# A change to a kernel

A Trainium2 kernel in raw Bass. Each change is traced through the code before it is run; then its result is given, and at the end why.

## The inputs

From the reference program:

~~~python
D_MODEL = 1024
BATCH = 1
SEQ = 512
DEPTH = 2
HEAD_DIM = 64
A_HEADS = 4
A_PATTERNS = ((128, 1), (512, 4), (2048, 16))
B_HEADS = 4
B_Q_RANK = 384
B_KV_RANK = 256
B_NOPE = 64
B_ROPE = 32
B_V = 64
C_Q_HEADS = 8
C_KV_HEADS = 2
GRID_W = 64
ROPE_THETA = 10000.0
REL_BUCKETS = 32
REL_MAX_DIST = 1024
D_FF = 4 * D_MODEL
Q_BLOCK = 128
EPS = 1e-6
NEG_BIG = -1e30
ALPHA = (2 * DEPTH) ** 0.25
BETA = (8 * DEPTH) ** -0.25
ADA_INIT = 0.1
A_W = A_HEADS * HEAD_DIM
IN_SIZES = (A_W, A_W, A_W,
            B_Q_RANK, B_KV_RANK, B_ROPE,
            C_Q_HEADS * HEAD_DIM, C_KV_HEADS * HEAD_DIM, C_KV_HEADS * HEAD_DIM)
IN_COLS = sum(IN_SIZES)
IN_SPLITS = tuple(int(v) for v in np.cumsum(IN_SIZES)[:-1])
MIX_OUT = A_W + B_HEADS * B_V + C_Q_HEADS * HEAD_DIM
kernel_name = 'hybrid_dilated_mla_axialgqa_encoder'
_drawn_inputs = setup_inputs
def setup_inputs(seed: int = 0) -> dict:
    key = jax.random.key(seed)
    ks = jax.random.split(key, 20)
    f32 = jnp.float32
    nrm = lambda k, shape, s: jax.random.normal(k, shape, f32) * s
    gain = lambda k, shape: 1.0 + 0.01 * jax.random.normal(k, shape, f32)
    return {
        'x': nrm(ks[0], (BATCH, SEQ, D_MODEL), 1.0),
        'c': nrm(ks[1], (BATCH, D_MODEL), 1.0),
        'w_ada': nrm(ks[2], (DEPTH, D_MODEL, 6 * D_MODEL), ADA_INIT * D_MODEL ** -0.5),
        'b_ada': nrm(ks[3], (DEPTH, 6 * D_MODEL), 0.01),
        'w_in': nrm(ks[4], (DEPTH, D_MODEL, IN_COLS), D_MODEL ** -0.5),
        'mla_q_norm': gain(ks[5], (DEPTH, B_Q_RANK)),
        'mla_w_uq': nrm(ks[6], (DEPTH, B_Q_RANK, B_HEADS * (B_NOPE + B_ROPE)), B_Q_RANK ** -0.5),
        'mla_kv_norm': gain(ks[7], (DEPTH, B_KV_RANK)),
        'mla_w_ukv': nrm(ks[8], (DEPTH, B_KV_RANK, B_HEADS * (B_NOPE + B_V)), B_KV_RANK ** -0.5),
        'gqa_q_norm': gain(ks[9], (DEPTH, HEAD_DIM)),
        'gqa_k_norm': gain(ks[10], (DEPTH, HEAD_DIM)),
        'rel_bias': nrm(ks[11], (REL_BUCKETS, A_HEADS), 0.5),
        'w_o': nrm(ks[12], (DEPTH, MIX_OUT, D_MODEL), BETA * MIX_OUT ** -0.5),
        'ln1_g': gain(ks[13], (DEPTH, D_MODEL)),
        'ln1_b': nrm(ks[14], (DEPTH, D_MODEL), 0.01),
        'w1': nrm(ks[15], (DEPTH, D_MODEL, D_FF), D_MODEL ** -0.5),
        'w2': nrm(ks[16], (DEPTH, D_FF, D_MODEL), BETA * D_FF ** -0.5),
        'ln2_g': gain(ks[17], (DEPTH, D_MODEL)),
        'ln2_b': nrm(ks[18], (DEPTH, D_MODEL), 0.01),
    }
def setup_inputs(seed=0):
    import zlib
    import numpy as np
    out = dict(_drawn_inputs(seed))
    spreads = {}
    factors = {'b_ada': 4.586,
     'mla_q_norm': 8.0,
     'mla_w_uq': 2.759,
     'mla_kv_norm': 8.0,
     'gqa_q_norm': 8.0,
     'gqa_k_norm': 8.0,
     'rel_bias': 3.589,
     'ln1_g': 3.778,
     'ln1_b': 3.781,
     'ln2_g': 3.9,
     'ln2_b': 3.82}
    for name, (base, spread) in spreads.items():
        noise = np.random.default_rng([zlib.crc32(name.encode()), seed]).standard_normal(out[name].shape)
        drawn = base * np.exp(spread * noise) if base else spread * noise
        out[name] = __import__('jax').numpy.asarray(drawn.astype(out[name].dtype))
    for name, factor in factors.items():
        out[name] = (out[name] * factor).astype(out[name].dtype)
    return out
~~~

## The kernel

This version passes the check below. Parts that the changes do not touch are left out, as marked.

~~~python
import concourse.bass as bass
from concourse import mybir
from contextlib import ExitStack
import numpy as np
D = 1024
S = 512
DEPTH = 2
P = 128
KT = D // P
TT = S // P
HD = 64
FF = 4 * D
GROUPS = FF // 512
# ... lines 14 to 18 left out
RING = 8
CHUNKS = [("w_in", 1440, 384), ("w_in", 1824, 384), ("w_in", 768, 384), ("w_in", 1152, 288),
          ("w_in", 512, 256), ("w_in", 0, 512), ("w_o", 0, 512), ("w_o", 512, 512)]
C_QA, C_QKV, B_CQ, B_CKV, A_V, A_QK, WO0, WO1 = range(8)
WO_ORDER = [4, 5, 6, 7, 0, 1, 2, 3]
PRE = 8 * len(CHUNKS)
SLABS = PRE + 16 * GROUPS
# ... lines 26 to 36 left out
JOB = {name: i for i, (name, _, _) in enumerate(JOBS)}
READY = {"lnp": 8, "lnq": 8, "tc": 4, "tk": 4, "tkv": 3, "uq": 4, "uk": 2, "bv": 4, "lnr": 8, "lns": 8}
A_PRE = sum(a for _, a, _ in JOBS)
D_PRE = sum(d for _, _, d in JOBS)
A_LAYER = A_PRE + 4 * (GROUPS - 1) + LATE + AHEAD
D_LAYER = D_PRE + 8 * (GROUPS - 1)
D_LAST = D_LAYER - 8
B_LAYER = sum(READY.values())
HEADS = [("C", h) for h in range(8)] + [("A", h) for h in range(4)] + [("B", h) for h in range(4)]
NH = len(HEADS)
# ... lines 47 to 59 stand in the diff
    return NOW + gm if gm < LATE else NBLK - AHEAD + gm - LATE if l < DEPTH - 1 and gm < LATE + AHEAD else None
def a_before(name):
    return sum(a for _, a, _ in JOBS[:JOB[name]])
def d_before(name):
    return sum(d for _, _, d in JOBS[:JOB[name]])
def ready_before(name):
    return sum(READY.get(n, 0) for n, _, _ in JOBS[:JOB[name]])
def trunk(nc, t_in, out, scratch):
    F32, F32R = mybir.dt.float32, mybir.dt.float32r
    ALU, ACT, AX = mybir.AluOpType, mybir.ActivationFunctionType, mybir.AxisListType
    with ExitStack() as ctx:
        usable = nc.sbuf_usable_end - nc.sbuf_base - 1024
        ctx.enter_context(nc.sbuf_tensor("arena", [P, usable // 4], F32))
# ... lines 73 to 88 left out
        smax = keep("smax", [P, 4, 4])
# ... lines 90 to 93 left out
        hT_hi = keep("hT_hi", [P, KT, S], F32R)
        hT_lo = keep("hT_lo", [P, KT, S], F32R)
        raw_at = cursor[0]
        slab_raw = keep("slab_raw", [P, RING, 512])
        slab_lo = nc.alloc_sbuf_tensor_at("slab_lo", [P, RING, 512], F32R, offset=raw_at)
        slab_hi = keep("slab_hi", [P, RING, 512], F32R)
# ... lines 100 to 105 left out
        ident = keep("ident", [P, P])
# ... lines 107 to 110 left out
        tmp = keep("tmp", [P, 2, S])
        colpack = keep("colpack", [P, 37])
        msq = keep("msq", [P, TT, 16])
        rms = keep("rms", [P, TT, 16])
        mone = keep("mone", [P, 8])
        line_up(1024)
        u0 = cursor[0]
        def over(name, shape, at, dt=F32):
            n = int(np.prod(shape[1:])) * 4
            assert u0 + at + n <= nc.sbuf_usable_end, (name, u0 + at + n, nc.sbuf_usable_end)
            return nc.alloc_sbuf_tensor_at(name, list(shape), dt, offset=u0 + at)
# ... lines 122 to 125 left out
        kB = over("kB", [P, 4, S], 26624)
        vA = over("vA", [P, TT, 256], 34816)
        vB = over("vB", [P, TT, 256], 38912)
        vC = over("vC", [P, TT, 128], 43008)
        q_hi = over("q_hi", [P, 2, S], 45056, F32R)
        q_lo = over("q_lo", [P, 2, S], 49152, F32R)
        k_hi = over("k_hi", [P, 2, S], 53248, F32R)
# ... lines 133 to 140 stand in the diff
        cst = over("cst", [P, TT, 640], 18432)
        rt1 = over("rt1", [P, 640], 28672)
        rt2 = over("rt2", [P, 640], 31232)
        rsq = over("rsq", [P, TT, 640], 45056)
# ... lines 145 to 155 left out
        lnx_g = nc.alloc_sbuf_tensor_at("lnx_g", [P, D], F32, offset=hT_at + 4 * 2 * S)
        lnx_b = nc.alloc_sbuf_tensor_at("lnx_b", [P, D], F32, offset=hT_at + 4 * KT * S + 4 * 2 * S)
# ... lines 158 to 167 left out
        bank = [ctx.enter_context(nc.psum_tensor(f"bank{i}", [P, 512], F32)) for i in range(8)]
# ... lines 169 to 172 left out
        def banks(job):
            name = JOBS[job][0]
            return SETS[name] if name in SETS else LOW if job % 2 else HIGH
# ... lines 176 to 178 left out
            return (ODD, EVEN, ODD) if u == 0 else (EVEN, ODD, EVEN)
        def ln_bank(job, k):
            return banks(JOB[job])[k // 2][:, 256 * (k % 2):256 * (k % 2) + 256]
        def pair_tmp(k):
# ... lines 183 to 190 stand in the diff
            sem, ("c_in", "rel_in", "table_in", "const_in", "x_in", "small_in", "up_in", "ln_in", "lnx_in",
                  "ropec_in"))
        slab_in = [sem(f"slab_in{i}") for i in range(RING)]
        ada_in = [sem(f"ada_in{i}") for i in range(2)]
        band_in = [sem(f"band_in{i}") for i in range(2)]
        band_out, stored = sem("band_out"), sem("stored")
        setup_pool, setup_dve, setup_act, setup_pe = map(sem, ("setup_pool", "setup_dve", "setup_act", "setup_pe"))
        slab_hi_done, slab_lo_done, slab_free = sem("slab_hi_done"), sem("slab_lo_done"), sem("slab_free")
        up_hi_done, up_lo_done = sem("up_hi_done"), sem("up_lo_done")
        ada_half, mod_ready = sem("ada_half"), sem("mod_ready")
        bank_ready, evac_act, evac_dve = sem("bank_ready"), sem("evac_act"), sem("evac_dve")
        aff_ready = sem("aff_ready")
        xhat_ready, xhat_high = sem("xhat_ready"), sem("xhat_high")
        x_ready = sem("x_ready")
        ht_ready = sem("ht_ready")
        csq_done, cms_done, crstd_done, c_roped = map(sem, ("csq_done", "cms_done", "crstd_done", "c_roped"))
        bms_done, brstd_done, kr_roped = sem("bms_done"), sem("brstd_done"), sem("kr_roped")
        wo_tile, ff_tile = sem("wo_tile"), sem("ff_tile")
        out_ready, out_early = sem("out_ready"), sem("out_early")
        cq_scaled, ckv_scaled = sem("cq_scaled"), sem("ckv_scaled")
# ... lines 211 to 219 stand in the diff
        passed = sem("passed")
        f32 = lambda ap: ap.bitcast(F32)
        def wait_apart(engine, semaphore, value):
            engine.wait_ge(semaphore, value)
            if not isinstance(value, int):
                engine.sem_inc(passed, 1)
        MV_MEAN, MV_VAR, MV_RSTD, MV_SHIFT = range(4)
        TWICE = (2, 3, 4, 5)
        def new_kv(i):
            return i == 0 or KV[i] != KV[i - 1]
# ... lines 230 to 245 stand in the diff
            sp.dma_start(c_col[:, 0, :], t_in["c_col"]).then_inc(c_in, 16)
            sp.dma_start(rel[:, :], t_in["rel_bias"]).then_inc(rel_in, 16)
            def ada_load(lay, col, half):
                src = t_in["w_ada"][lay, 512 * half:512 * half + 512, col].rearrange("(k p) n -> p k n", p=P)
                sp.dma_start(ada_w[:, half, :, :], src).then_inc(ada_in[half], 16)
                if half == 0:
                    sp.dma_start(ada_b[0:1, :], t_in["b_ada"][lay, :, col]).then_inc(ada_in[0], 16)
            sp.wait_ge(setup_pool, 1)
            for n in range(2 * AHEAD):
                if n >= 2:
                    sp.wait_ge(ada_half, n - 1)
                ada_load(0, slice(512 * (n // 2), 512 * (n // 2) + 512), n % 2)
                if n == 1:
                    sp.dma_start(onehot[:, :], t_in["onehot"]).then_inc(table_in, 16)
                    sp.dma_start(lncnt[:, :], t_in["lncnt"].broadcast_to([P, 1024])).then_inc(table_in, 16)
                if n == 3:
                    sp.dma_start(X[:, :, :], t_in["x"].rearrange("(t p) d -> p t d", p=P)).then_inc(x_in, 16)
# ... lines 263 to 268 left out
            for l in range(DEPTH):
                for i in range(PRE):
# ... lines 271 to 285 left out
                    for n in ADA_LOADS.get(i, ()):
                        wait_apart(sp, ada_half, l * 2 * NBLK + (2 * AHEAD + n - 1))
                        ada_load(l, slice(512 * (AHEAD + n // 2), 512 * (AHEAD + n // 2) + 512), n % 2)
                    if i == 55:
                        wait_apart(sp, slab_free, l * SLABS + RING + 8 * (A_QK + 1))
                        if l > 0:
                            sp.dma_start(lnx_g[:, :], t_in["ln_rows"][l, 0:1, :].broadcast_to([P, D])
                                         ).then_inc(lnx_in, 16)
                            sp.dma_start(lnx_b[:, :], t_in["ln_rows"][l, 1:2, :].broadcast_to([P, D])
                                         ).then_inc(lnx_in, 16)
                        wait_apart(sp, ada_half, l * 2 * NBLK + 2 * (AHEAD + NOW))
                        for h in range(4):
                            if h >= 2:
                                wait_apart(sp, maxed, l * UNITS + 4 * (7 + h))
# ... lines 300 to 306 stand in the diff
                    for k in range(8):
                        slab(slot + k, t_in["w1"][l, k * P:(k + 1) * P, bass.ds(g * 512, 512)], at + k)
                def w2_slabs(g, at, slot):
                    for j in range(2):
# ... lines 311 to 313 left out
                w1_slabs(0, l * SLABS + PRE + 1, 0)
                def group_slabs(gm, block=None):
                    w1_slabs(gm + 1, l * SLABS + gm * 16 + (PRE + 8 + 1), 0)
                    if block is not None:
                        lay, at, col = block
                        for half in range(2):
                            wait_apart(sp, ada_half, at + half)
# ... lines 321 to 335 left out
            def store(done, n, t, j):
                cols = slice(512 * j, 512 * j + 512)
# ... lines 338 to 348 left out
        def _(pool):
            steps = [0]
            def step(ins):
                ins.then_inc(pool_step, 1)
                steps[0] += 1
                return steps[0]
# ... lines 355 to 362 left out
            def after(n):
                pool.wait_ge(pool_step, n)
            for l in range(DEPTH):
                def affine_part(t, part, gain, shift):
                    j = part % 2
                    xs = X[:, t, 512 * j:512 * j + 512]
                    if part < 2:
                        step(pool.tensor_tensor(xs, xs, gain[:, 512 * j:512 * j + 512], ALU.mult))
                        return
                    after(steps[0])
                    ins = pool.tensor_tensor(xs, xs, shift[:, 512 * j:512 * j + 512], ALU.add)
                    if part == 2:
                        step(ins)
                    else:
                        ins.then_inc(x_ready, 1)
# ... lines 378 to 387 left out
                def normalise(n):
                    for t in range(TT):
# ... lines 390 to 393 left out
                        pool.tensor_scalar(xs, xs, mv[:, t, MV_SHIFT:MV_SHIFT + 1], 1.0, ALU.add, ALU.mult
                                           ).then_inc(xhat_high, 1)
                for t in range(TT):
                    wait_apart(pool, cms_done, l * TT + t + 1)
                    inv_sqrt(rms[:, t, 0:10], msq[:, t, 0:10], 10, crstd_done)
                for n in range(2 * TT):
                    wait_apart(pool, bms_done, l * 8 + n + 1)
                    j = 10 + n // TT
# ... lines 402 to 421 stand in the diff
                pool.wait_ge(ln_in, l * 32 + 32)
                wait_apart(pool, h2_ready, l * 32 + 8)
                for t in range(TT):
                    for part in range(4):
                        affine_part(t, part, lnrow[:, 0, :], lnrow[:, 1, :])
                if l < DEPTH - 1:
                    normalise(1)
            def early_gain(t, j):
                cols = slice(512 * j, 512 * j + 512)
                xs = X[:, t, cols]
                return step(pool.tensor_tensor(xs, xs, lnrow[:, 0, cols], ALU.mult))
            def early_shift(t, j, at):
                cols = slice(512 * j, 512 * j + 512)
                xs = X[:, t, cols]
                after(at)
                pool.tensor_tensor(xs, xs, lnrow[:, 1, cols], ALU.add).then_inc(out_early, 1)
# ... lines 438 to 454 left out
        def _(act):
# ... lines 456 to 466 left out
            for l in range(DEPTH):
# ... lines 468 to 557 left out
                for t in range(TT):
                    act.activation(sq_cq[:, t, :], cq[:, t, :], ACT.Square, scale=RQ ** -0.5,
                                   accum_out=msq[:, t, 10:11]).then_inc(bms_done, 1)
# ... lines 561 to 575 left out
                for b in range(3):
                    act.wait_ge(bank_ready, l * B_LAYER + ready_before("tk") + b + 2)
                    act.activation(cqT_hi[:, b, :], banks(JOB["tk"])[1 + b][:, :], ACT.Copy,
                                   scale=colpack[:, 32 + b:33 + b]).then_inc(bT_hi_done, 1)
# ... lines 580 to 582 left out
                for t in range(TT):
                    act.activation(sq_ckv[:, t, :], ckv[:, t, 0:RKV], ACT.Square, scale=RKV ** -0.5,
                                   accum_out=msq[:, t, 11:12]).then_inc(bms_done, 1)
# ... lines 586 to 595 left out
                for b in range(2):
                    act.wait_ge(bank_ready, l * B_LAYER + ready_before("tkv") + b + 1)
                    act.activation(ckvT_hi[:, b, :], banks(JOB["tkv"])[b][:, :], ACT.Copy,
                                   scale=colpack[:, 35 + b:36 + b]).then_inc(bT_hi_done, 1)
# ... lines 600 to 613 left out
                for b in range(2):
                    act.wait_ge(bank_ready, l * B_LAYER + ready_before("uq") + b + 1)
                    src = banks(JOB["uq"])[b]
                    act.activation(qB[0:64, 2 * b, :], src[0:64, :], ACT.Copy, scale=SC_B)
                    evac(qB[0:64, 2 * b + 1, :], src[64:128, :], scale=SC_B)
                for b in range(2):
                    act.wait_ge(bank_ready, l * B_LAYER + ready_before("uk") + b + 1)
                    src = banks(JOB["uk"])[b]
                    act.activation(kB[0:64, 2 * b, :], src[0:64, :], ACT.Copy)
                    evac(kB[0:64, 2 * b + 1, :], src[64:128, :])
# ... lines 624 to 637 stand in the diff
                    s, qs, at, _ = head_q(i)
                    act.activation(q_hi[at, s, :], qs[at, :], ACT.Copy).then_inc(head_hi, 1)
                act.wait_ge(evac_act, l * A_LAYER + a_before("ad1"))
                prepare_k(0)
                prepare_q(0)
                ada_evac("ad1", 2)
                ada_evac("ad2", 4)
                act.wait_ge(evac_act, l * A_LAYER + a_before("wo0"))
                act.wait_ge(evac_dve, l * D_LAYER + d_before("wo0"))
                for s in range(ATT_STEPS):
                    if s < UNITS:
                        m, _ = HEADS[s // TT]
# ... lines 650 to 688 stand in the diff
                for k in range(8):
                    ln_evac("lns", 1, k)
                R0 = SLABS // RING
                ROUND = (PRE + 8) // RING
                for k in range(4):
                    act.wait_ge(slab_in[k], (l * R0 + (ROUND + 1)) * 16)
                    act.activation(slab_hi[:, k, :], slab_raw[:, k, :], ACT.Copy).then_inc(slab_hi_done, 1)
                act.wait_ge(slab_free, l * SLABS + RING + PRE + 8)
                for f in range(4):
                    if f >= 2:
                        act.wait_ge(h2_ready, l * 32 + f - 1)
                    act.activation(relu[:, f % 2, :], banks(JOB["w1"])[f][:, :], ACT.Relu).then_inc(evac_act, 1)
# ... lines 701 to 737 left out
            def last_norm(t, j):
                cols = slice(512 * j, 512 * j + 512)
# ... lines 740 to 749 left out
        def _(dve):
            steps = [0]
# ... lines 752 to 760 left out
            def ada_piece(k, slot):
                dst = ada_sum[:, slot, :]
# ... lines 763 to 786 left out
            for l in range(DEPTH):
# ... lines 788 to 790 left out
                def step(ins):
                    ins.then_inc(dve_step, 1)
                    steps[0] += 1
# ... lines 794 to 918 left out
                for b in range(2):
                    dve.wait_ge(bank_ready, l * B_LAYER + ready_before("uq") + 2 + b + 1)
                    ins = dve.tensor_tensor(tmp[:, b, :], banks(JOB["uq"])[2 + b][:, :], ropeT[:, b, :], ALU.mult)
                    ins.then_inc(evac_dve, 1)
                dve.wait_ge(evac_dve, l * D_LAYER + d_before("uk"))
                for h in range(4):
# ... lines 925 to 939 stand in the diff
                    dve.wait_ge(head_hi, l * NH + i + 1)
                    dst = q_lo[at, s, :] if to is None else q_hi[to, s, :]
                    dve.tensor_tensor(dst, qs[at, :], f32(q_hi[at, s, :]), ALU.subtract).then_inc(head_ready, 1)
                prepare_k(0)
                prepare_q(0)
                for s in range(ATT_STEPS):
                    if s < UNITS:
                        m, h = HEADS[s // TT]
                        dve.wait_ge(scored, l * UNITS + s + 1)
                        if s >= 4:
                            dve.wait_ge(exped, l * UNITS + s - 3)
                        if m == "A":
                            qt = s % TT
                            if qt == 0:
                                dve.wait_ge(band_in[h % 2], (l * 2 + h // 2 + 1) * 16)
                            wait_apart(dve, transposed, l * UNITS + s - 3)
                            dve.tensor_tensor_reduce(prob[:, s % 4, :], bank[s % 3][:, :],
                                                     bands[h % 2][:, 384 - P * qt:896 - P * qt], -1.0, 3.0e38,
                                                     ALU.add, ALU.min, smax[:, s % 4, 0:1]).then_inc(maxed, 1)
# ... lines 959 to 993 stand in the diff
                                      ).then_inc(evac_dve, 1)
                    gated[0] += 1
                    return l * D_LAYER + gated[0]
                def add_to_x(n, t, j, at):
                    xs = X[:, t, 512 * j:512 * j + 512]
                    dve.wait_ge(evac_dve, at)
                    if n == 0:
                        step(dve.scalar_tensor_tensor(out=xs, in0=xs, scalar=ALPHA, in1=sqr[:, t % 2, :],
                                                      op0=ALU.mult, op1=ALU.add))
# ... lines 1003 to 1081 left out
                def add_up(set_, j, gm, done):
                    dve.wait_ge(slab_free, done)
                    for t in range(TT):
                        dst = acc[:, t, 512 * j:512 * j + 512]
# ... lines 1086 to 1193 left out
                def last_gain(t, j):
                    cols = slice(512 * j, 512 * j + 512)
# ... lines 1196 to 1200 left out
                def last_shift(t, j, at):
                    cols = slice(512 * j, 512 * j + 512)
# ... lines 1203 to 1224 left out
        def _(pe):
# ... lines 1226 to 1241 left out
            for l in range(DEPTH):
                def free_after(job):
                    j = JOB[job]
                    a = a_before(job) - (JOBS[j - 1][1] if j >= 1 else 0)
                    d = d_before(job) - (JOBS[j - 1][2] if j >= 1 else 0)
                    if a:
                        pe.wait_ge(evac_act, l * A_LAYER + a)
                    if d:
                        pe.wait_ge(evac_dve, l * D_LAYER + d)
                def three(dst, a_hi, a_lo, w_hi, w_lo, first, last):
                    pe.matmul(dst, a_hi, w_hi, start=first, stop=False)
                    pe.matmul(dst, a_hi, w_lo, start=False, stop=False)
                    return pe.matmul(dst, a_lo, w_hi, start=False, stop=last)
                def slab_ready(at):
                    pe.wait_ge(slab_hi_done, at)
                    pe.wait_ge(slab_lo_done, at)
# ... lines 1258 to 1279 left out
                def chunk_job(job, chunk, width):
                    free_after(job)
                    for k in range(8):
                        kt = WO_ORDER[k] if chunk >= WO0 else k
                        i = 8 * chunk + k
                        slab_ready(l * SLABS + i + 1)
                        if chunk == A_QK:
                            by_column(banks(JOB[job]), k, hT_hi[:, kt, :], hT_lo[:, kt, :], k == 0, k == 7)
                        else:
                            by_token(banks(JOB[job]), k, width, hT_hi[:, kt, :], hT_lo[:, kt, :], k == 0, k == 7)
# ... lines 1290 to 1306 left out
                def wo_second():
                    free_after("wo1")
                    for p in range(2):
                        for k in range(8):
                            kt = WO_ORDER[k]
# ... lines 1312 to 1345 left out
                def ada_job(job, n):
                    free_after(job)
                    for b in range(2):
                        pe.wait_ge(ada_half, l * 2 * NBLK + 2 * (AHEAD + n + b) + 2)
                        src, dst = ada_sum[:, (n + b) % 4, :], banks(JOB[job])[b]
# ... lines 1351 to 1408 left out
                for t in range(TT):
# ... lines 1410 to 1413 left out
                    ins.then_inc(bank_ready, 1)
                ada_job("ad1", 2)
                ada_job("ad2", 4)
                pe.wait_ge(evac_act, l * A_LAYER + a_before("wo0"))
                pe.wait_ge(evac_dve, l * D_LAYER + d_before("wo0"))
                def score(u):
                    i, qt = divmod(u, TT)
                    m, _ = HEADS[i]
                    if qt == 0:
                        pe.wait_ge(head_ready, l * NH + i + 1)
                    if u >= 3:
                        pe.wait_ge(exped, l * UNITS + u - 2)
                    dst = bank[u % 3][:, :]
                    q = slice(qt * P, qt * P + P)
                    s, ks = i % 2, KV[i] % 2
                    if m == "B":
# ... lines 1430 to 1467 stand in the diff
                def w2_half(set_, gm, u, j, at, mod=None, more=False):
                    for f in range(4):
                        slab_ready(at + f + 1)
                        for t in range(TT):
                            if mod is not None and f == 0 and t == TT - 1:
                                pe.wait_ge(evac_act, mod)
                            ins = three(set_[t][:, :], h2_hi[:, u, f, t * P:(t + 1) * P],
                                        h2_lo[:, u, f, t * P:(t + 1) * P], slab_hi[:, 4 * j + f, :],
                                        slab_lo[:, 4 * j + f, :], f == 0, f == 3 and not more)
                        ins.then_inc(slab_free, 1)
# ... lines 1478 to 1531 left out
                            pe.wait_ge(evac_dve, l * D_LAYER + D_LAST + 4)
                            transpose_x("lnp", 0, range(8), l + 1)
                else:
                    for t in range(2, TT):
# ... lines 1536 to 1542 stand in the diff
    def ang(pos, dim):
        inv = f(10000.0) ** (-np.arange(0, dim, 2, dtype=f) / f(dim))
        return (pos.astype(f)[:, None] * inv[None, :]).astype(f)
    def rot(a):
        c, s = np.cos(a).astype(f), np.sin(a).astype(f)
        return np.concatenate([c, c], -1), np.concatenate([-s, s], -1)
    cb, sb_ = rot(ang(tok, ROPE))
    cr, sr = rot(ang(tok // 64, HD // 2))
    cc, sc = rot(ang(tok % 64, HD // 2))
# ... lines 1552 to 1565 left out
def kernel(x, c, w_ada, b_ada, w_in, mla_q_norm, mla_w_uq, mla_kv_norm, mla_w_ukv, gqa_q_norm, gqa_k_norm,
# ... lines 1567 to 1570 left out
    cols = lambda a: g(a).reshape(DEPTH, -1, P).transpose(0, 2, 1)
# ... lines 1572 to 1603 left out
~~~

## The check

Each version is built for the chip and then run in the instruction-level simulator with its race detector on. The run must end, and the outputs must be finite and agree with the reference within bounds. A version can fail by a data race, a semaphore race, a deadlock, NaN or inf, wrong values, a read of memory that it has not written, or a refusal by the build. The simulator fills memory that was never written with NaN and refuses most reads of bytes that still belong to an earlier tile.

## Change 1, to the kernel above

~~~diff
--- before.py
+++ after.py
@@ -47,13 +47,21 @@
 KV = [i // 4 if i < 8 else i - 6 for i in range(NH)]
 NKV = KV[-1] + 1
 UNITS = NH * TT
-T_LAG, LO_LAG, PV_LAG = 3, 4, 6
-ATT_STEPS = UNITS + 8
-AFFINE_FROM = 8
-def affine_unit(l, u):
-    return l > 0 and AFFINE_FROM <= u < AFFINE_FROM + 4 * TT
-def sums_by_dve(l, u):
-    return sum(affine_unit(m, v) for m in range(l) for v in range(UNITS)) + sum(affine_unit(l, v) for v in range(u))
+PAIRS = NH // 2
+T_LAG, LO_LAG, PV_LAG = 2, 3, 4
+Y_LAG = 8 + PV_LAG + 1
+ATT_STEPS = UNITS + Y_LAG - 8 + 2
+AFFINE_IN = {1: 3, 2: 3, 3: 3, 4: 3, 5: 2, 6: 2}
+def turns():
+    out = []
+    for s in range(ATT_STEPS):
+        if 0 <= s - T_LAG < UNITS:
+            out.append(("P", s - T_LAG))
+        if s >= Y_LAG and (s - Y_LAG) % 8 == 0:
+            out.append(("Y", (s - Y_LAG) // 8))
+    return out
+TURNS = turns()
+TURN = {job: n for n, job in enumerate(TURNS)}
 OUT_AT = [(4 + h // 2, h % 2) if m == "C" else (h // 2, h % 2) if m == "A" else (2 + h // 2, h % 2)
           for m, h in HEADS]
 def block_in_step(l, gm):
@@ -133,8 +141,8 @@
         k_lo = over("k_lo", [P, 2, S], 57344, F32R)
         v_hi = over("v_hi", [P, 2, TT, HD], 61440, F32R)
         v_lo = over("v_lo", [P, 2, TT, HD], 63488, F32R)
-        pt_hi = over("pt_hi", [P, 2, TT, 256], 65536, F32R)
-        pt_lo = over("pt_lo", [P, 2, TT, 256], 73728, F32R)
+        pt_hi = over("pt_hi", [P, 4, TT, P], 65536, F32R)
+        pt_lo = over("pt_lo", [P, 4, TT, P], 73728, F32R)
         prob = over("prob", [P, 4, S], 81920)
         bands = [nc.alloc_sbuf_tensor_at(f"band{i}", [P, 896], F32, offset=ada_at + 8192 * i) for i in range(2)]
         ckv = over("ckv", [P, TT, 288], 0)
@@ -183,8 +191,14 @@
             return tmp[:, (k % 4) // 2, 256 * (k % 2):256 * (k % 2) + 256]
         def pair_cols(p):
             return slice(256 * p, 256 * p + 256)
-        def t_bank(u):
-            return bank[(3, 4, 7)[u % 3]]
+        def t_bank(job):
+            return bank[(3, 7, 4)[TURN[job] % 3]]
+        def y_sb(p):
+            return tmp[:, p % 2, :].rearrange("p (t f) -> p t f", t=TT)
+        def sums(i):
+            return smax[:, :, 2 + i % 2]
+        def rsum(i):
+            return rms[:, :, 12 + i % 2]
         def sem(name):
             return ctx.enter_context(nc.semaphore(name))
         c_in, rel_in, table_in, const_in, x_in, small_in, up_in, ln_in, lnx_in, ropec_in = map(
@@ -211,9 +225,10 @@
         bT_hi_done = sem("bT_hi_done")
         k_hi_done, head_hi, head_ready, v_hi_done, v_ready = map(
             sem, ("k_hi_done", "head_hi", "head_ready", "v_hi_done", "v_ready"))
-        scored, maxed, exped, summed, normed, transposed, pt_hi_done, pt_ready, pv_done, y_hi_done, y_ready = map(
-            sem, ("scored", "maxed", "exped", "summed", "normed", "transposed", "pt_hi_done", "pt_ready",
-                  "pv_done", "y_hi_done", "y_ready"))
+        scored, maxed, exped, transposed, pt_hi_done, pt_ready, pv_done = map(
+            sem, ("scored", "maxed", "exped", "transposed", "pt_hi_done", "pt_ready", "pv_done"))
+        recip_done, y_scaled, y_turned, y_hi_done, y_ready = map(
+            sem, ("recip_done", "y_scaled", "y_turned", "y_hi_done", "y_ready"))
         h2_ready, acc_zero = sem("h2_ready"), sem("acc_zero")
         var_ready, rstd_ready, shift_ready = sem("var_ready"), sem("rstd_ready"), sem("shift_ready")
         dve_step, pool_step = sem("dve_step"), sem("pool_step")
@@ -230,16 +245,23 @@
         def head_k(i):
             m, h = HEADS[i]
             if m == "B":
-                return KV[i] % 2, kB[:, h, :], [(slice(0, 96), slice(0, 96))]
+                own = (slice(0, 96), slice(0, 96))
+                return KV[i] % 2, kB[:, h, :], [own], [own]
             ksrc, kp = (kC[:, :], 64 * (h // 4)) if m == "C" else (qkA[:, 2 + h // 2, :], 64 * (h % 2))
             at = slice(kp, kp + 64)
-            return KV[i] % 2, ksrc, [(at, at), (at, slice(64 - kp, 128 - kp))]
+            both = [(at, at), (at, slice(64 - kp, 128 - kp))]
+            return KV[i] % 2, ksrc, both, both if m == "C" else both[:1]
         def head_q(i):
             m, h = HEADS[i]
             if m == "B":
                 return i % 2, qB[:, h, :], slice(0, 96), None
             qp = 64 * (h % 2)
             return i % 2, (qC if m == "C" else qkA)[:, h // 2, :], slice(qp, qp + 64), slice(64 - qp, 128 - qp)
+        def v_src(i):
+            m, h = HEADS[i]
+            if m == "C":
+                return vC[:, :, 64 * (h // 4):64 * (h // 4) + 64]
+            return (vA if m == "A" else vB)[:, :, 64 * h:64 * h + 64]
         block = ctx.enter_context(nc.Block())
         @block.sync
         def _(sp):
@@ -300,7 +322,7 @@
                             src = bass.AP(tensor=scratch.tensor, offset=scratch.offset + h * P * 1024 + 127,
                                           ap=[[1023, P], [1, 896]])
                             sp.dma_start(bands[h % 2][:, :], src).then_inc(band_in[h % 2], 16)
-                wait_apart(sp, y_ready, l * NH + NH)
+                wait_apart(sp, y_ready, l * PAIRS + PAIRS)
                 sp.dma_start(lnrow[:, 0, :], t_in["ln_rows"][l, 2:3, :].broadcast_to([P, D])).then_inc(ln_in, 16)
                 sp.dma_start(lnrow[:, 1, :], t_in["ln_rows"][l, 3:4, :].broadcast_to([P, D])).then_inc(ln_in, 16)
                 def w1_slabs(g, at, slot):
@@ -402,20 +424,45 @@
                     inv_sqrt(rms[:, n % TT, j:j + 1], msq[:, n % TT, j:j + 1], 1, brstd_done)
                 if l == 0:
                     pool.sem_inc(x_ready, TT)
-                for u in range(UNITS):
-                    p = prob[:, u % 4, :]
-                    if affine_unit(l, u):
-                        pool.wait_ge(summed, sums_by_dve(l, u) + 1)
-                    else:
-                        pool.wait_ge(exped, l * UNITS + u + 1)
-                        after(step(pool.tensor_tensor(smax[:, u % 4, 2:3], smax[:, u % 4, 1:2], mone[:, 0:1], ALU.pow)))
-                    pool.tensor_scalar(p, p, smax[:, u % 4, 2:3], 1.0, ALU.mult, ALU.mult).then_inc(normed, 1)
-                    if l > 0 and u == AFFINE_FROM:
-                        pool.wait_ge(bank_ready, l * B_LAYER + 16)
-                        pool.wait_ge(lnx_in, 32)
-                    if affine_unit(l, u):
-                        n = u - AFFINE_FROM
-                        affine_part(n // 4, n % 4, lnx_g, lnx_b)
+                def k_parts(i):
+                    ks, ksrc, for_hi, for_lo = head_k(i)
+                    pool.wait_ge(scored, l * UNITS + 4 * (i - 1))
+                    for at, to in for_hi:
+                        n = step(pool.tensor_copy(k_hi[to, ks, :], ksrc[at, :]))
+                    after(n)
+                    for at, to in for_lo:
+                        step(pool.tensor_tensor(k_lo[to, ks, :], ksrc[at, :], f32(k_hi[at, ks, :]), ALU.subtract))
+                def q_low(i):
+                    ps, qs, at, to = head_q(i)
+                    pool.wait_ge(head_hi, l * NH + i + 1)
+                    to_lo = q_lo[at, ps, :] if to is None else q_hi[to, ps, :]
+                    pool.tensor_tensor(to_lo, qs[at, :], f32(q_hi[at, ps, :]), ALU.subtract).then_inc(head_ready, 1)
+                def v_low(i):
+                    pool.wait_ge(v_hi_done, l * NKV + KV[i] + 1)
+                    pool.tensor_tensor(v_lo[:, KV[i] % 2, :, :], v_src(i), f32(v_hi[:, KV[i] % 2, :, :]),
+                                       ALU.subtract).then_inc(v_ready, 1)
+                def reciprocals(i):
+                    pool.wait_ge(exped, l * UNITS + 4 * i + 4)
+                    if i >= 2:
+                        pool.wait_ge(y_scaled, l * NH + i - 1)
+                    pool.tensor_tensor(rsum(i), sums(i), mone[:, 0:TT], ALU.pow).then_inc(recip_done, 1)
+                part = 0
+                for i in range(NH):
+                    if i + 1 < NH:
+                        if new_kv(i + 1):
+                            k_parts(i + 1)
+                        q_low(i + 1)
+                    if new_kv(i):
+                        v_low(i)
+                    if i >= 1:
+                        reciprocals(i - 1)
+                    for _ in range(AFFINE_IN.get(i, 0) if l > 0 else 0):
+                        if part == 0:
+                            pool.wait_ge(bank_ready, l * B_LAYER + 16)
+                            pool.wait_ge(lnx_in, 32)
+                        affine_part(part // 4, part % 4, lnx_g, lnx_b)
+                        part += 1
+                reciprocals(NH - 1)
                 normalise(0)
                 wait_apart(pool, bank_ready, l * B_LAYER + B_LAYER)
                 pool.memset(acc[:, :, :], 0.0).then_inc(acc_zero, 1)
@@ -624,14 +671,9 @@
                 for t in range(TT):
                     act.wait_ge(bank_ready, l * B_LAYER + ready_before("bv") + t + 1)
                     evac(vB[:, t, :], banks(JOB["bv"])[t][:, 0:256])
-                def v_src(i):
-                    m, h = HEADS[i]
-                    if m == "C":
-                        return vC[:, :, 64 * (h // 4):64 * (h // 4) + 64]
-                    return (vA if m == "A" else vB)[:, :, 64 * h:64 * h + 64]
                 def prepare_k(i):
-                    ks, ksrc, parts = head_k(i)
-                    for at, to in parts:
+                    ks, ksrc, for_hi, _ = head_k(i)
+                    for at, to in for_hi:
                         ins = act.activation(k_hi[to, ks, :], ksrc[at, :], ACT.Copy)
                     ins.then_inc(k_hi_done, 1)
                 def prepare_q(i):
@@ -650,39 +692,36 @@
                         act.wait_ge(maxed, l * UNITS + s + 1)
                         if s >= 4:
                             act.wait_ge(transposed, l * UNITS + s - 3)
+                        if s >= 8 and s % TT == 0:
+                            act.wait_ge(recip_done, l * NH + s // TT - 1)
                         src = prob[:, s % 4, :] if m == "A" else bank[s % 3][:, :]
                         act.activation(prob[:, s % 4, :], src, ACT.Exp, bias=smax[:, s % 4, 0:1],
-                                       scale=-1.0 if m == "A" else 1.0, accum_out=smax[:, s % 4, 1:2]
-                                       ).then_inc(exped, 1)
+                                       scale=-1.0 if m == "A" else 1.0,
+                                       accum_out=sums(s // TT)[:, s % TT:s % TT + 1]).then_inc(exped, 1)
                     u = s - T_LAG
                     if 0 <= u < UNITS:
                         act.wait_ge(transposed, l * UNITS + u + 1)
-                        half = u // 2
-                        if half >= 2 and u % 2 == 0:
-                            act.wait_ge(pv_done, l * (UNITS // 2) + half - 1)
-                        act.activation(pt_hi[:, half % 2, :, (u % 2) * P:(u % 2) * P + P],
-                                       t_bank(u)[:, :].rearrange("p (k q) -> p k q", k=TT), ACT.Copy
+                        if u >= 4:
+                            act.wait_ge(pv_done, l * UNITS + u - 3)
+                        act.activation(pt_hi[:, u % 4, :, :],
+                                       t_bank(("P", u))[:, :].rearrange("p (k q) -> p k q", k=TT), ACT.Copy
                                        ).then_inc(pt_hi_done, 1)
+                    p, off = divmod(s - Y_LAG, 8)
+                    if off == 0 and p >= 0:
+                        act.wait_ge(y_turned, l * PAIRS + p + 1)
+                        kt = OUT_AT[2 * p][0]
+                        if kt == 2:
+                            act.wait_ge(x_ready, l * 8 + 4)
+                        act.activation(hT_hi[:, kt, :], t_bank(("Y", p))[:, :], ACT.Copy).then_inc(y_hi_done, 1)
                     i = s // TT
-                    if s % TT == 2 and 2 <= i:
-                        j = i - 2
-                        act.wait_ge(pv_done, l * (UNITS // 2) + 2 * (j + 1))
-                        kt, hf = OUT_AT[j]
-                        if (kt, hf) == (2, 0):
-                            act.wait_ge(x_ready, l * 8 + 4)
-                        act.activation(hT_hi[64 * hf:64 * hf + 64, kt, :], bank[5 + j % 2][0:64, :], ACT.Copy
-                                       ).then_inc(y_hi_done, 1)
                     if s % TT == 0 and i + 1 < NH:
                         if i >= 1:
                             act.wait_ge(scored, l * UNITS + 4 * i)
                         prepare_q(i + 1)
-                    if s % TT == 2 and i < NH and new_kv(i):
+                    if s % TT == 1 and i < NH and new_kv(i):
                         if i >= 2:
-                            act.wait_ge(pv_done, l * (UNITS // 2) + 2 * (i - 1))
+                            act.wait_ge(pv_done, l * UNITS + 4 * (i - 1))
                         act.activation(v_hi[:, KV[i] % 2, :, :], v_src(i), ACT.Copy).then_inc(v_hi_done, 1)
-                    if s % TT == 3 and i + 2 < NH and new_kv(i + 2):
-                        act.wait_ge(scored, l * UNITS + 4 * (i + 1))
-                        prepare_k(i + 2)
                 for i in range(56, 64):
                     split(i, 512)
                 norm_entry("lnr", 1, 64, 512, l, lambda t: norm_low(0, t))
@@ -925,15 +964,10 @@
                     ins = dve.tensor_tensor(qB[64:96, h, :], tmp[32 * h:32 * h + 32, 0, :],
                                             tmp[32 * h:32 * h + 32, 1, :], ALU.add)
                 step(ins)
-                def v_src(i):
-                    m, h = HEADS[i]
-                    if m == "C":
-                        return vC[:, :, 64 * (h // 4):64 * (h // 4) + 64]
-                    return (vA if m == "A" else vB)[:, :, 64 * h:64 * h + 64]
                 def prepare_k(i):
-                    ks, ksrc, parts = head_k(i)
-                    dve.wait_ge(k_hi_done, l * NKV + KV[i] + 1)
-                    for at, to in parts:
+                    ks, ksrc, _, for_lo = head_k(i)
+                    dve.wait_ge(k_hi_done, l + 1)
+                    for at, to in for_lo:
                         step(dve.tensor_tensor(k_lo[to, ks, :], ksrc[at, :], f32(k_hi[at, ks, :]), ALU.subtract))
                 def prepare_q(i):
                     s, qs, at, to = head_q(i)
@@ -959,35 +993,26 @@
                         else:
                             dve.tensor_reduce(smax[:, s % 4, 0:1], bank[s % 3][:, :], AX.X, ALU.max, negate=True
                                               ).then_inc(maxed, 1)
-                    u = s - 1
-                    if 0 <= u < UNITS and affine_unit(l, u):
-                        dve.wait_ge(exped, l * UNITS + u + 1)
-                        if u >= 4:
-                            dve.wait_ge(normed, l * UNITS + u - 3)
-                        dve.reciprocal(smax[:, u % 4, 2:3], smax[:, u % 4, 1:2]).then_inc(summed, 1)
                     u = s - LO_LAG
                     if 0 <= u < UNITS:
-                        half = u // 2
                         dve.wait_ge(pt_hi_done, l * UNITS + u + 1)
-                        cols = slice((u % 2) * P, (u % 2) * P + P)
-                        dve.tensor_tensor(pt_lo[:, half % 2, :, cols],
-                                          t_bank(u)[:, :].rearrange("p (k q) -> p k q", k=TT),
-                                          f32(pt_hi[:, half % 2, :, cols]), ALU.subtract).then_inc(pt_ready, 1)
-                    i = s // TT
-                    if s % TT == 3 and 2 <= i:
-                        j = i - 2
-                        dve.wait_ge(y_hi_done, l * NH + j + 1)
-                        kt, hf = OUT_AT[j]
-                        dve.tensor_tensor(hT_lo[64 * hf:64 * hf + 64, kt, :], bank[5 + j % 2][0:64, :],
-                                          f32(hT_hi[64 * hf:64 * hf + 64, kt, :]), ALU.subtract).then_inc(y_ready, 1)
-                    if s % TT == 1 and i + 1 < NH:
-                        prepare_q(i + 1)
-                    if s % TT == 0 and 1 <= i and i + 1 < NH and new_kv(i + 1):
-                        prepare_k(i + 1)
-                    if s % TT == 3 and i < NH and new_kv(i):
-                        dve.wait_ge(v_hi_done, l * NKV + KV[i] + 1)
-                        dve.tensor_tensor(v_lo[:, KV[i] % 2, :, :], v_src(i), f32(v_hi[:, KV[i] % 2, :, :]),
-                                          ALU.subtract).then_inc(v_ready, 1)
+                        dve.tensor_tensor(pt_lo[:, u % 4, :, :],
+                                          t_bank(("P", u))[:, :].rearrange("p (k q) -> p k q", k=TT),
+                                          f32(pt_hi[:, u % 4, :, :]), ALU.subtract).then_inc(pt_ready, 1)
+                    i, off = divmod(s - PV_LAG - TT, TT)
+                    if off == 0 and 0 <= i < NH:
+                        dve.wait_ge(pv_done, l * UNITS + 4 * i + 4)
+                        dve.wait_ge(recip_done, l * NH + i + 1)
+                        dve.tensor_tensor(y_sb(i // 2)[:, :, 64 * (i % 2):64 * (i % 2) + 64],
+                                          bank[5 + i % 2][:, 0:256].rearrange("p (t d) -> p t d", t=TT),
+                                          rsum(i).unsqueeze(2).broadcast_to([P, TT, HD]), ALU.mult
+                                          ).then_inc(y_scaled, 1)
+                    p, off = divmod(s - Y_LAG - 1, 8)
+                    if off == 0 and p >= 0:
+                        dve.wait_ge(y_hi_done, l * PAIRS + p + 1)
+                        kt = OUT_AT[2 * p][0]
+                        dve.tensor_tensor(hT_lo[:, kt, :], t_bank(("Y", p))[:, :], f32(hT_hi[:, kt, :]),
+                                          ALU.subtract).then_inc(y_ready, 1)
                 gated = [0]
                 def take(src, n, t, j):
                     dve.tensor_tensor(sqr[:, t % 2, :], src[:, :], gate[:, n, 512 * j:512 * j + 512], ALU.mult
@@ -1430,38 +1455,71 @@
                         ins = three(dst, q_hi[0:96, s, q], q_lo[0:96, s, q], k_hi[0:96, ks, :], k_lo[0:96, ks, :],
                                     True, True)
                     else:
+                        at = head_q(i)[2] if m == "A" else slice(0, P)
                         pe.matmul(dst, q_hi[:, s, q], k_hi[:, ks, :], start=True, stop=False)
-                        ins = pe.matmul(dst, q_hi[:, s, q], k_lo[:, ks, :], start=False, stop=True)
+                        ins = pe.matmul(dst, q_hi[at, s, q], k_lo[at, ks, :], start=False, stop=True)
                     ins.then_inc(scored, 1)
-                for s in range(ATT_STEPS):
+                def turn_bank_free(job):
+                    n = TURN[job] - 3
+                    if n >= 0:
+                        kind, x = TURNS[n]
+                        if kind == "P":
+                            pe.wait_ge(pt_ready, l * UNITS + x + 1)
+                        else:
+                            pe.wait_ge(y_ready, l * PAIRS + x + 1)
+                def turn_prob(u):
+                    pe.wait_ge(exped, l * UNITS + u + 1)
+                    turn_bank_free(("P", u))
+                    for k in range(TT):
+                        ins = pe.transpose(t_bank(("P", u))[:, k * P:(k + 1) * P], prob[:, u % 4, k * P:(k + 1) * P],
+                                           ident[:, :])
+                    ins.then_inc(transposed, 1)
+                def turn_y(p):
+                    pe.wait_ge(y_scaled, l * NH + 2 * p + 2)
+                    turn_bank_free(("Y", p))
+                    for t in range(TT):
+                        ins = pe.transpose(t_bank(("Y", p))[:, t * P:(t + 1) * P], y_sb(p)[:, t, :], ident[:, :])
+                    ins.then_inc(y_turned, 1)
+                def values(u):
+                    i, qt = divmod(u, TT)
+                    pe.wait_ge(pt_ready, l * UNITS + u + 1)
+                    if qt == 0:
+                        pe.wait_ge(v_ready, l * NKV + KV[i] + 1)
+                        if i >= 2:
+                            pe.wait_ge(y_scaled, l * NH + i - 1)
+                    dst, vs = bank[5 + i % 2][:, 64 * qt:64 * qt + 64], KV[i] % 2
+                    for k in range(TT):
+                        ins = three(dst, pt_hi[:, u % 4, k, :], pt_lo[:, u % 4, k, :], v_hi[:, vs, k, :],
+                                    v_lo[:, vs, k, :], k == 0, k == TT - 1)
+                    ins.then_inc(pv_done, 1)
+                for s in range(UNITS + PV_LAG):
                     if s < UNITS:
                         score(s)
-                    u = s - T_LAG
-                    if 0 <= u < UNITS:
-                        pe.wait_ge(normed, l * UNITS + u + 1)
-                        if u >= 3:
-                            pe.wait_ge(pt_ready, l * UNITS + u - 2)
-                        for k in range(TT):
-                            ins = pe.transpose(t_bank(u)[:, k * P:(k + 1) * P], prob[:, u % 4, k * P:(k + 1) * P],
-                                               ident[:, :])
-                        ins.then_inc(transposed, 1)
-                    half, odd = divmod(s - PV_LAG, 2)
-                    if 0 <= half < UNITS // 2:
-                        i = half // 2
-                        if not odd:
-                            pe.wait_ge(pt_ready, l * UNITS + 2 * half + 2)
-                            pe.wait_ge(v_ready, l * NKV + KV[i] + 1)
-                            if half % 2 == 0 and i >= 2:
-                                pe.wait_ge(y_ready, l * NH + i - 1)
-                        dst = bank[5 + i % 2][0:64, (half % 2) * 256:(half % 2) * 256 + 256]
-                        vs, ps = KV[i] % 2, half % 2
-                        for k in (2 * odd, 2 * odd + 1):
-                            ins = three(dst, v_hi[:, vs, k, :], v_lo[:, vs, k, :], pt_hi[:, ps, k, :], pt_lo[:, ps, k, :],
-                                        k == 0, k == TT - 1)
-                        if odd:
-                            ins.then_inc(pv_done, 1)
-                pe.wait_ge(y_ready, l * NH + NH)
-                chunk_job("wo0", WO0, 512)
+                    if 0 <= s - T_LAG < UNITS:
+                        turn_prob(s - T_LAG)
+                    p, off = divmod(s - Y_LAG, 8)
+                    if off == 0 and p >= 0:
+                        turn_y(p)
+                    if 0 <= s - PV_LAG:
+                        values(s - PV_LAG)
+                def wo_first():
+                    free_after("wo0")
+                    pe.wait_ge(y_ready, l * PAIRS + PAIRS - 1)
+                    for k in range(8):
+                        kt = WO_ORDER[k]
+                        if k == 1:
+                            turn_y(PAIRS - 1)
+                        if k == 7:
+                            pe.wait_ge(y_ready, l * PAIRS + PAIRS)
+                        slab_ready(l * SLABS + 8 * WO0 + k + 1)
+                        for t in range(TT):
+                            if k == 0 and t == 2:
+                                pe.wait_ge(y_scaled, l * NH + NH)
+                            ins = three(banks(JOB["wo0"])[t][:, :], hT_hi[:, kt, t * P:(t + 1) * P],
+                                        hT_lo[:, kt, t * P:(t + 1) * P], slab_hi[:, k, :], slab_lo[:, k, :],
+                                        k == 0, k == 7)
+                        ins.then_inc(slab_free, 1)
+                wo_first()
                 wo_second()
                 first_group()
                 wait_apart(pe, evac_act, l * A_LAYER + a_before("w1"))
@@ -1536,7 +1594,7 @@
                         for j in range(2):
                             for f in range(4):
                                 last_group((t,), j, f)
-DVE_STEPS = 237
+DVE_STEPS = 223
 def _tables():
     f = np.float32
     tok = np.arange(S)
~~~

### Trace

1. Hunks in order.
- Constants: lags 2, 3, 4; `Y_LAG` 13; `ATT_STEPS` 71; `AFFINE_IN`; `TURNS`.
- `pt_hi`, `pt_lo`: four slots of [TT, P], 8192 bytes each as before.
- `t_bank` by turn over banks 3, 7, 4; `y_sb` in `tmp`; `sums` in `smax[:, :, 2:4]`; `rsum` in `rms[:, :, 12:14]`.
- Semaphores: `summed`, `normed` go; `recip_done`, `y_scaled`, `y_turned` come.
- `head_k` gives separate hi and lo lists; `v_src` shared.
- SP: `y_ready` counted in pairs.
- Pool: normalisation removed; `k_parts`, `q_low`, `v_low`, `reciprocals`, affine parts.
- ACT: `prepare_k` for head 0 only; Exp into `sums`; `pt_hi`; `hT_hi` from Y turns.
- DVE: `prepare_k`; `pt_lo`; scaling into `y_sb`; `hT_lo`.
- PE: score, turns, `values`, `wo_first`.
- `DVE_STEPS` 223.

2. Counts. KV = 0,0,0,0,1,1,1,1,2..9; new heads 0, 4, 8..15. DVE loses the `step` calls of `prepare_k` for head 4 (2), heads 8-11 (8), heads 12-15 (4): 14, and 237 - 14 = 223. `k_hi_done` gains one per layer, matching `l + 1`. `head_ready`: DVE 1 + Pool 15 = 16. `v_ready` 10 = NKV, `recip_done` and `y_scaled` 16, `y_ready` 8. Affine parts 3+3+3+3+2+2 = 16. Y0..Y7 fall at s = 13, 21, ..., 69; ACT reaches 69 and DVE 70, both inside 71. PE's loop ends at 67 with Y6 at 61; Y7 comes in `wo_first`.

3. Can two engines' increments meet a `head_ready` wait? Pool `q_low(1)` waits only `head_hi >= l*16+2`. ACT's `prepare_q(1)` stands at s = 0 after Exp(0), which waits `maxed >= 1`, hence `scored >= 1`, hence PE's `head_ready >= l*16+1`. DVE's increment is therefore first. The same chain puts DVE's read of `q_hi` slot 0 before Pool's later work.

4. `k_parts(i)`: does it overwrite a slot that PE still reads? It waits `scored >= 4*(i-1)`, heads up to i-2 scored. Head 4: slot 1, unused so far in the layer. Head 8 (KV 2, slot 0): 28, last reader head 3. Head 9 (slot 1): 32, last reader head 7. Head 15 (slot 1): 56, reader head 13. The `k_lo` subtraction follows `after(n)`. For A heads `k_lo` is written only at `at`, and `head_q(i)[2]` is 64*(h%2), equal to `kp`; the product is q_hi·k_hi + q_lo·k_hi + q_hi·k_lo. B scores read `[0:96]`, exactly `own`.

5. Who orders the `k_lo` writes before PE's read? They increment only `pool_step`. `score(4i)` waits `pe.wait_ge(head_ready, l * NH + i + 1)`, the increment of the next Pool instruction, `q_low(i)`, with no `after` between them. The Trainium skill, "GPSIMD Engine Reference", states that each core serves its own 16 partitions, starts the next instruction after finishing its share, and that an instruction completes only when all eight cores signal, idle ones included. Completion of `q_low(i)` thus follows every core's share of the `k_lo` writes, and PE reads them after that. `q_low` itself reads `q_hi[at]`, written by ACT and guarded by `head_hi`; it reads nothing the previous Pool instruction wrote.

6. Pool operands: all in SBUF. `k_hi[to]` from `ksrc[at]` shifts 64 partitions for heads 4 and 8-11, as does `q_hi[to]` in `q_low`. Both inputs of each subtraction start on the same partition. Whether Pool accepts a shifted output or a float32r output, the Trainium skill does not say; this stays an open build risk. `mone` is [P, 8], so `0:TT` is in bounds; its setup lines are left out.

7. `sums` and `rsum`. Exp(s) writes `smax[:, s%4, 2 + i%2]`; the maximum stays in column 0. `reciprocals(i)` waits `exped >= 4i+4`, all four entries. Rewrite by head i+2: at s = 8, `recip_done >= 1`; at s = 60, 14, head 13. `rsum(i)` is rewritten after `y_scaled >= i-1`, the read for head i-2. Columns 12, 13 lie apart from the 0..11 of `inv_sqrt`. Unnormalised probabilities times `rsum` per token and q tile gives softmax·V.

8. `prob` slot s%4: ACT waits `transposed >= s-3`; `turn_prob(u)` waits `exped >= u+1`. PE at step s scores s (`exped >= s-2`), then turns s-2 (`exped >= s-1`); ACT's Exp(s-2) needs turn s-6, already issued. No cycle there.

9. Turn banks. Order: P0..P11 are turns 0..11, Y0 is 12, P12 is 13. Y0 waits on turn 9 (`pt_ready >= 10`), DVE step 12. P12 (s = 14) waits on P10, DVE step 13. P14 (turn 15, s = 16) waits `y_ready >= 1`, DVE step 14. ACT's copy precedes DVE's read of the same bank through `pt_hi_done` or `y_hi_done`. Y7 is turn 71, bank (3,7,4)[2] = 4; it waits `pt_ready >= 63`.

10. `pt` slots: ACT waits `pv_done >= u-3`, values(u-4), issued at PE step u; DVE's `pt_lo` write follows through `pt_hi_done`. `values` opens group qt with `start`, clearing the bank's bits only after the earlier group has closed, so its data stay. DVE reads bank 5+i%2 at step 4i+8 after `pv_done >= 4i+4`; head i+2 writes it at PE step 4i+12 after `y_scaled >= i+1`. `turn_y(0)` at 13 needs `y_scaled >= 2`, DVE step 12, needing values(7) at step 11.

11. Pool progress. `reciprocals(i-1)` sits behind `q_low(i+1)` (ACT step 4i) and `v_low(i)` (ACT step 4i+1, waiting values(4i-5) from PE step 4i-1). Its consumers are ACT and DVE at step 4i+4. `score(4i+4)` needs only `q_low(i+1)`. All lie later, so no deadlock. `v_hi` overwrite waits `pv_done >= 4(i-1)`, and `v_lo` follows `v_hi_done`.

12. `y_sb(p)` rewrite: is Y(p-2)'s transpose finished? For p = 2 the scaling is at DVE step 24; DVE step 14 waited `y_hi_done >= 1`, downstream of `y_turned >= 1`. First use of `tmp`: DVE's rope adds read it earlier; scaling waits `pv_done >= 4`, downstream of `head_ready` from a later DVE instruction.

13. `hT` order: pairs give kt 4,5,6,7,0,1,2,3, equal to `WO_ORDER`. `lnx` overlies kt 2-3; `x_ready >= l*8+4` at Y6 (s = 61) comes from Pool iteration 6.

14. `wo_first`: `SETS` and `JOBS` are left out, so `banks("wo0")` is not visible. At entry `y_ready >= 7` frees Y6's bank (turn 62, bank 4); PE waited `pt_ready >= 64` (P62, P63 in banks 3, 7) and `y_scaled >= 14`. Bank 6 is read until `y_scaled >= 16`, awaited at t == 2; bank 5 (head 14, DVE step 64) precedes `pt_ready >= 64` (step 66). Score banks were released by `exped`. A set free of bank 4 is required, since Y7 writes there mid-group; the reordering to (3, 7, 4) fits that.

15. Weighing. No printed line leaves a certain fault. The riskiest new access is PE's read of `k_lo`, closed by `pe.wait_ge(head_ready, l * NH + i + 1)` through per-core order on Pool; a race report there is the leading alternative, then the shifted Pool outputs and the unprinted wo0 banks. The version is expected to pass.

Verdict before the run: it passes the check (chance of passing: 66 in 100).

### Result

The version failed with a data race.

~~~text
RaceCondition: Serialization hazard (Pool instruction with Q7 core 0 reading SBUF partitions 64-79 then Pool instruction with Q7 core 4 reading SBUF partitions 64-79): the earlier instruction is Pool instruction #35 and engine Pool is only synchronized with Pool instructions through #34 when the current instruction issues; two Q7 cores both reading, or both writing, the same 16 SBUF partitions at the same time can corrupt data and hang the Pool engine (seen on trn2 hardware). Make the Pool engine wait for the earlier instruction's completion before it issues the current one.
Earlier instruction:
I-1577 :  PL TensorTensor wait:S[head_hi]>=2 out=[dt.float32r@q_hi_86_set+512:[[1024, 64], [1, 512]]] in=[dt.float32@qC_79_set+131072:[[2048, 64], [1, 512]], dt.float32@q_hi_86_set+66048:[[1024, 64], [1, 512]]] op=AluOpType.subtract  update:S[head_ready]++1
Current instruction:
I-1579 :  PL TensorTensor wait:S[v_hi_done]>=1 out=[dt.float32r@v_lo_91_set:[[512, 128], [1, 256]]] in=[dt.float32@vC_85_set:[[512, 128], [128, 4], [1, 64]], dt.float32@v_hi_90_set:[[512, 128], [1, 256]]] op=AluOpType.subtract  update:S[v_ready]++1
~~~

## Trying a fix

I-1577 is `q_low(1)`: `head_q(1)` gives partitions 64-127, so Q7 core 0, counted from the operand's start, reads 64-79. I-1579 is `v_low(0)`, over 128 partitions, where core 4 reads 64-79. Nothing between them waits for `head_ready`; Pool is synchronized only through #34, and I-1577 is #35. The change set this off by moving these subtractions to Pool. Step 5 checked data order, not cores. The reverse order has the slip too: `v_low(0)` before `q_low(2)`, and full-width reciprocals or affine parts before `k_parts`, whose `scored` wait does not follow them. Pool must wait for completion at each such boundary. Waiting directly behind each helper's last instruction, on the semaphore it already increments, serves every successor, `k_parts` and affine parts included.

~~~diff
--- before.py
+++ after.py
@@ -433,4 +433,5 @@
                     for at, to in for_lo:
                         step(pool.tensor_tensor(k_lo[to, ks, :], ksrc[at, :], f32(k_hi[at, ks, :]), ALU.subtract))
+                    after(steps[0])
                 def q_low(i):
                     ps, qs, at, to = head_q(i)
@@ -438,8 +439,10 @@
                     to_lo = q_lo[at, ps, :] if to is None else q_hi[to, ps, :]
                     pool.tensor_tensor(to_lo, qs[at, :], f32(q_hi[at, ps, :]), ALU.subtract).then_inc(head_ready, 1)
+                    pool.wait_ge(head_ready, l * NH + i + 1)
                 def v_low(i):
                     pool.wait_ge(v_hi_done, l * NKV + KV[i] + 1)
                     pool.tensor_tensor(v_lo[:, KV[i] % 2, :, :], v_src(i), f32(v_hi[:, KV[i] % 2, :, :]),
                                        ALU.subtract).then_inc(v_ready, 1)
+                    pool.wait_ge(v_ready, l * NKV + KV[i] + 1)
                 def reciprocals(i):
                     pool.wait_ge(exped, l * UNITS + 4 * i + 4)
@@ -447,4 +450,5 @@
                         pool.wait_ge(y_scaled, l * NH + i - 1)
                     pool.tensor_tensor(rsum(i), sums(i), mone[:, 0:TT], ALU.pow).then_inc(recip_done, 1)
+                    pool.wait_ge(recip_done, l * NH + i + 1)
                 part = 0
                 for i in range(NH):
@@ -463,4 +467,8 @@
                         affine_part(part // 4, part % 4, lnx_g, lnx_b)
                         part += 1
+                        if part % 4:
+                            after(steps[0])
+                        else:
+                            pool.wait_ge(x_ready, l * 8 + part // 4)
                 reciprocals(NH - 1)
                 normalise(0)
~~~

Every helper in Pool's head loop now ends completed, so half-width and full-width instructions no longer overlap. Inside `k_parts`, the unwaited pairs keep each partition on one core. The waits need only Pool's own increments, plus DVE's first `head_ready`, which precedes `head_hi >= 2`; no cycle follows. The `x_ready` count takes eight per layer, as ACT's `l * 8 + 4` does. Later hidden faults, such as the unprinted wo0 banks, remain the main risk. Chance of passing: 73 in 100.

The patched version passed the check.

The pass confirms that the waits remove the reported overlap; the patched version was not run on a chip. The fault is cured with the change kept, but with more order than the rule on cores needs: `v_low` before `reciprocals`, the affine parts among themselves, and the helpers of heads 12-15 all start at partition 0, and the `after(steps[0])` closing `k_parts` separates instructions on the same cores. Overlap between Pool instructions is given up there. No run tested a hunk alone.

## Why change 1 failed

The deciding rule comes from the message: two Q7 cores must not both read, or both write, the same 16 partitions at once, whatever the tensors. Cores are counted from the operand's start partition. Before the change these half-width subtractions ran on DVE, while Pool's printed work in this loop, the normalising and the affine parts, covered all partitions from 0. The message reports corruption and hangs on trn2; this kernel on a chip is not run.

The trace in hindsight. Step 6 saw the shift ("as does `q_hi[to]` in `q_low`") and filed it as "an open build risk". It never asked which core touches an operand that starts at partition 64. Step 5 assumed that "each core serves its own 16 partitions" and, between Pool's own instructions, tested only that `q_low` "reads nothing the previous Pool instruction wrote". That fixed map is false for such an operand: core k handles partitions start+16k to start+16k+15. Step 11 visited `q_low` and `v_low` for deadlock and for the order on `v_hi`, not for cores. Step 15's "No printed line leaves a certain fault" is false: `q_low(1)` and `v_low(0)` stand printed with no wait on `head_ready` between them.

Two counts are false. Step 9: Y7 (turn 71) waits on turn 68, P61, `pt_ready >= 62`, not 63. Step 14: Y6 is turn 66, bank 3, not turn 62, bank 4.

The alternative named, PE's read of `k_lo`, is closed by `pe.wait_ge(head_ready, l * NH + i + 1)` on the increment of the later `q_low(i)`, with or without the `after(steps[0])` behind the `k_lo` writes; the patched version without that line is not run. The shifted Pool outputs remain there and build.

To carry over. Where two Pool instructions both read, or both write, the same 16 partitions through operands whose different start partitions put them on different cores, the later one must issue after the earlier one's completion, even where they share no bytes or are not adjacent. Operands that keep each partition on one core do not need that wait for this rule.
